# A change to a kernel

A Trainium2 kernel in Tile for eight cores. Each change is traced through the code before it is run; then its result is given, and at the end why.

## The inputs

From the reference program:

~~~python
D_MODEL = 1024
BATCH = 1
SEQ = 2048
DEPTH = 2
DEC_BATCH = 1
DEC_SEQ = 256
PAST_LEN = 128
N_MIXERS = 2
N_ATTN_LAYERS = (DEPTH + 1) // 2
N_FNET_LAYERS = DEPTH // 2
DA_HEADS = 8
DA_HEAD_DIM = D_MODEL // DA_HEADS // 2
DA_V_DIM = 2 * DA_HEAD_DIM
FN_GROUPS = 8
FN_GROUP_DIM = D_MODEL // FN_GROUPS
Q_BLOCK = 128
EPS = 1e-6
SUBLN_EPS = 1e-5
LAMBDA_STD = 0.1
kernel_name = "diffattn_fnet_interleaved_encoder"
_drawn_inputs = setup_float32
def setup_float32(seed: int = 0) -> dict:
    key = jax.random.key(0)
    ks = jax.random.split(key, 16)
    D = D_MODEL
    na, nf = N_ATTN_LAYERS, N_FNET_LAYERS
    nrm = jax.random.normal
    return {
        "x_prompt": nrm(ks[0], (BATCH, SEQ, D), jnp.float32),
        "x_sample": nrm(ks[1], (DEC_BATCH, DEC_SEQ, D), jnp.float32),
        "attn_norm": 1.0 + 0.01 * nrm(ks[2], (na, D), jnp.float32),
        "attn_w_in": nrm(ks[3], (na, D, 4 * D), jnp.float32) * D ** -0.5,
        "attn_lambda_q1": LAMBDA_STD * nrm(ks[4], (na, DA_HEAD_DIM), jnp.float32),
        "attn_lambda_k1": LAMBDA_STD * nrm(ks[5], (na, DA_HEAD_DIM), jnp.float32),
        "attn_lambda_q2": LAMBDA_STD * nrm(ks[6], (na, DA_HEAD_DIM), jnp.float32),
        "attn_lambda_k2": LAMBDA_STD * nrm(ks[7], (na, DA_HEAD_DIM), jnp.float32),
        "attn_subln": 1.0 + 0.01 * nrm(ks[8], (na, DA_V_DIM), jnp.float32),
        "attn_w_out": nrm(ks[9], (na, D, D), jnp.float32) * D ** -0.5,
        "fnet_norm": 1.0 + 0.01 * nrm(ks[10], (nf, D), jnp.float32),
        "fnet_w_in": nrm(ks[11], (nf, D, 2 * D), jnp.float32) * D ** -0.5,
        "fnet_w_out": nrm(ks[12], (nf, D, D), jnp.float32) * D ** -0.5,
        "final_norm": 1.0 + 0.01 * nrm(ks[13], (D,), jnp.float32),
    }
def setup_float32(seed=0):
    import zlib
    import numpy as np
    out = dict(_drawn_inputs(seed))
    spreads = {}
    factors = {'attn_norm': 5.878,
     'attn_lambda_k1': 3.78,
     'attn_lambda_q2': 3.988,
     'attn_subln': 8.0,
     'fnet_norm': 8.0,
     'final_norm': 5.483}
    for name, (base, spread) in spreads.items():
        noise = np.random.default_rng([zlib.crc32(name.encode()), seed]).standard_normal(out[name].shape)
        drawn = base * np.exp(spread * noise) if base else spread * noise
        out[name] = __import__('jax').numpy.asarray(drawn.astype(out[name].dtype))
    for name, factor in factors.items():
        out[name] = (out[name] * factor).astype(out[name].dtype)
    return out
def setup_inputs():
    return {k: jnp.asarray(v).astype(jnp.bfloat16) for k, v in setup_float32(0).items()}
~~~

## The kernel

This version passes the check below.

~~~python
import numpy as np
import concourse.bass as bass
from concourse import mybir
from concourse.libnrt import PhysicalAddress
from concourse.replica_groups import logical_to_physical_core_id, get_dma_mask_from_physical
F32, F16, BF = mybir.dt.float32, mybir.dt.float16, mybir.dt.bfloat16
ALU = mybir.AluOpType
AF = mybir.ActivationFunctionType
GROUPS = [list(range(8))]
S = 2048
SS = 256
T = S + SS
D = 1024
KT = 8
OWN = 288
def input_shard_spec():
    return {}
def _tables():
    k2 = np.arange(128)
    ang = 2 * np.pi * np.outer(k2, k2) / 128
    cs = np.concatenate([np.cos(ang), np.sin(ang)], 1) / 16.0
    csn = np.stack([cs, -cs], 1)
    s = np.arange(1024)
    m = np.arange(512)
    ae = 2 * np.pi * (np.outer(s, 2 * m) % 2048) / 2048
    ao = 2 * np.pi * (np.outer(s, 2 * m + 1) % 2048) / 2048
    df = np.stack([np.cos(ae), np.sin(ae), np.cos(ao), np.sin(ao)], 1) / 64.0
    df = df.reshape(8, 128, 4, 512).transpose(1, 0, 2, 3)
    ny = ((-1.0) ** np.arange(128) / 64.0).reshape(128, 1)
    s2 = np.arange(256)
    a2 = 2 * np.pi * (np.outer(s2, s2) % 256) / 256
    sc = 8.0 / np.sqrt(256.0 * 128.0)
    ds = np.stack([np.cos(a2), -np.sin(a2)], 1) * sc
    ds = ds.reshape(2, 128, 2, 256).transpose(1, 0, 2, 3)
    slopes = np.repeat((8.0 * 2.0 ** -(np.arange(8) + 1.0))[:, None], 128, 1)[:, :, None]
    f16 = lambda a: np.ascontiguousarray(a).astype(np.float16)
    return dict(csn=f16(csn), df=f16(df), ny=f16(ny), ds=f16(ds),
                slopes=np.ascontiguousarray(slopes).astype(np.float32),
                idh=np.eye(128, dtype=np.float16),
                m32=np.ascontiguousarray((np.arange(128)[:, None] % 32 == np.arange(128)[None, :] % 32) / 1024.0).astype(np.float32))
def kernel(tc, ins, outs):
    nc = tc.nc
    ENG = mybir.EngineType
    with tc.manual_schedule(engines={ENG.PE, ENG.DVE, ENG.Activation, ENG.SP, ENG.Pool}):
        _body(tc, ins, outs)
def _body(tc, ins, outs):
    nc = tc.nc
    from contextlib import ExitStack
    ENG = mybir.EngineType
    tb = {k: nc.inline_tensor(v, name="tab_" + k) for k, v in _tables().items()}
    PSUM = bass.MemoryType.PSUM
    xp, xs = ins["x_prompt"], ins["x_sample"]
    w_in = ins["attn_w_in"]
    pid_a = nc.scalar.partition_id()
    pid_g = nc.gpsimd.partition_id()
    def after(dma, inst, reason):
        tc.add_manual_dep(dma.ins, inst.ins.name, mybir.DependencyInfo(mybir.DependencyClass.Sync, mybir.DependencyReason.DATA), reason=reason)
    def opened(outs_, sems):
        x = tc.collective(replica_groups=GROUPS, shared_outs=outs_, sems=sems)
        return x, x.__enter__()
    def a2a(cc, k, dst, src):
        inc = cc.remote_dma_broadcast_einops(dst[:], src[:], remote_sem=cc.sems[k], rearrange="R P S F -> S P R F")
        cc.wait_inc(cc.sems[k], inc, acquire=[dst[:]])
    with ExitStack() as es, nc.allow_non_contiguous_dma(reason="small loads"):
        per = es.enter_context(tc.sbuf_pool(name="per", bufs=1))
        att = es.enter_context(tc.sbuf_pool(name="att", bufs=1))
        ones_bf = per.tile([128, 128], BF, name="ones_bf")
        nc.vector.memset(ones_bf[:], 1.0)
        ones_f = per.tile([128, 128], F32, name="ones_f")
        nc.vector.memset(ones_f[:], 1.0)
        nhalf = per.tile([128, 18], F32, name="nhalf")
        nc.vector.memset(nhalf[:], -0.5)
        epsx = per.tile([128, 1], F32, name="epsx")
        nc.vector.memset(epsx[:], 1e-6)
        idh = per.tile([128, 128], F16, name="idh")
        idb = per.tile([128, 128], BF, name="idb")
        qT = att.tile([128, T], F16, name="qT")
        kT = att.tile([128, T], F16, name="kT")
        V = att.tile([128, 18, 129], F16, name="V")
        zg = att.tile([128, 18, 128], F16, name="zg")
        bias = att.tile([128, 3968], F16, name="bias")
        xown = per.tile([128, KT, OWN], BF, name="xown")
        slope = per.tile([128, 1], F32, name="slope")
        neglam = per.tile([128, 1], F32, name="neglam")
        gsub = per.tile([128, 1], F32, name="gsub")
        gf = per.tile([128, KT], F32, name="gf")
        gab = per.tile([128, KT], BF, name="gab")
        gfb = per.tile([128, KT], BF, name="gfb")
        gsb = per.tile([128, 1], BF, name="gsb")
        lamv = per.tile([128, 4, 64], BF, name="lamv")
        rc = per.tile([128, 18], F32, name="rc")
        rch = per.tile([128, 18], F32, name="rch")
        rsS = per.tile([128, SS], F32, name="rsS")
        send1 = per.tile([128, 8, OWN], F16, name="send1")
        xw = es.enter_context(tc.sbuf_pool(name="xw", bufs=1))
        xT = xw.tile([128, KT, T], BF, name="xT")
        wg = xw.tile([128, KT, 4, 128], F16, name="wg")
        late = es.enter_context(tc.sbuf_pool(name="late", bufs=1, reuse_waits="tile"))
        wo = late.tile([128, KT, D], BF, name="wo")
        wo_src = ins["attn_w_out"][0].rearrange("(t p) c -> p t c", p=128)
        wi_src = ins["fnet_w_in"][0].rearrange("(t p) c -> p t c", p=128)
        with tc.tile_pool(name="aps", bufs=1, space=PSUM) as ap, tc.sbuf_pool(name="atw", bufs=1, reuse_waits="tile") as aw:
            big = lambda: ap.tile([128, 1024], F32, name="sp", bufs=3)
            bank = lambda shape=(128, 512), dt=F32: ap.tile(list(shape), dt, name="ob", bufs=2)
            rs = aw.tile([128, S], F32, name="rs")
            def load_w(eng, pid, j):
                wb = aw.tile([128, KT, 128], BF, name="wb%d" % j, tag="ost", bufs=2)
                eng.dma_start(out=wb[:], in_=w_in[0, :, bass.ds(pid * 128 + j * 1024, 128)].rearrange("(t p) c -> p t c", p=128))
                return wb
            wbs = {}
            nc.gpsimd.dma_start(out=slope[:], in_=tb["slopes"][bass.ds(pid_g, 1), :, :].rearrange("a p o -> (a p) o"))
            nc.scalar.dma_start(out=gab[:], in_=ins["attn_norm"][0].rearrange("(t p) -> p t", p=128))
            for j in (1, 0):
                wbs[j] = load_w(nc.scalar, pid_a, j)
            nc.scalar.preload_act_table_set("natural_log_exp_and_others")
            for o, n in ((0, 256), (256, 256), (512, 512), (1024, 512), (1536, 512)):
                nc.sync.dma_start(out=xT[:, :, o:o + n], in_=xp[0, o:o + n, :], transpose=True)
            pid_s = nc.sync.partition_id()
            wbs[2] = load_w(nc.sync, pid_s, 2)
            nc.sync.dma_start(out=xT[:, :, 2048:2304], in_=xs[0], transpose=True)
            wbs[3] = load_w(nc.sync, pid_s, 3)
            for i, nm in enumerate(("attn_lambda_q1", "attn_lambda_k1", "attn_lambda_q2", "attn_lambda_k2")):
                nc.sync.dma_start(out=lamv[:, i, :], in_=ins[nm][0:1, :].to_broadcast([128, 64]))
            nc.sync.dma_start(out=gsb[:], in_=ins["attn_subln"].rearrange("o p -> p o"))
            nc.sync.dma_start(out=idh[:], in_=tb["idh"][:])
            nc.sync.dma_start(out=gfb[:], in_=ins["fnet_norm"][0].rearrange("(t p) -> p t", p=128))
            bm = aw.tile([128, 2, 128], F16, name="bm", tag="y", bufs=2)
            nc.gpsimd.iota(bm[:, 0], pattern=[[-1, 128]], base=0, channel_multiplier=1, allow_small_or_imprecise_dtypes=True)
            nc.gpsimd.iota(bm[:, 1], pattern=[[1, 128]], base=0, channel_multiplier=-1, allow_small_or_imprecise_dtypes=True)
            nc.gpsimd.iota(bias[:, 0:1920], pattern=[[-1, 1920]], base=1920, channel_multiplier=1, allow_small_or_imprecise_dtypes=True)
            nc.gpsimd.iota(bias[:, 2048:3968], pattern=[[1, 1920]], base=128, channel_multiplier=-1, allow_small_or_imprecise_dtypes=True)
            nc.vector.tensor_tensor(bias[:, 1920:2048], bm[:, 0], bm[:, 1], op=ALU.max)
            nc.gpsimd.memset(V[:, :, 128:129], 1.0)
            warm = aw.tile([128, 512], BF, name="warm", tag="sqj", bufs=2)
            nc.vector.memset(warm[:], 0.0)
            wp = bank()
            for i in range(9):
                nc.tensor.matmul(wp[:], ones_bf[:], warm[:], start=True, stop=True)
            kq0, k2, k3 = big(), big(), big()
            kp = [kq0[:, 0:512], None, k2[:, 0:512], k3[:, 0:512]]
            qp0 = kq0[:, 512:1024]
            sqs = {}
            sss = {}
            def proj(out, j, o, n, ts=range(KT)):
                for t in ts:
                    nc.tensor.matmul(out, wg[:, t, j, :], xT[:, t, o:o + n], start=t == 0, stop=t == KT - 1)
            def fold_w(eng, j):
                eng.tensor_mul(wg[:, :, j, :], wbs[j][:], gab[:].unsqueeze(2).to_broadcast([128, KT, 128]))
            def squares(ci, o, n, tags=("pt", "pt")):
                if n == 512:
                    lo, hi = [aw.tile([128, 4, 512], BF, name="sq%d" % i, tag=tags[i], bufs=7 if tags[i] == "pt" else 3) for i in range(2)]
                else:
                    sq = aw.tile([128, KT, n], BF, name="sqS", tag="p", bufs=3)
                    lo, hi = sq[:, 0:4, :], sq[:, 4:8, :]
                nc.vector.tensor_mul(lo[:, 0:4, :], xT[:, 0:4, o:o + n], xT[:, 0:4, o:o + n])
                nc.scalar.activation(hi[:, 0:3, :], xT[:, 4:7, o:o + n], AF.Square)
                nc.gpsimd.tensor_mul(hi[:, 3, :], xT[:, 7, o:o + n], xT[:, 7, o:o + n])
                nc.vector.tensor_add(lo[:, 0:4, :], lo[:, 0:4, :], hi[:, 0:4, :])
                sqs[ci] = lo
            def rsqrt(out, ps):
                nc.scalar.activation(out, ps, AF.Ln, scale=1.0 / D, bias=epsx[:, 0:1])
                nc.scalar.activation(out, out, AF.Exp, scale=-0.5)
            def rstd(ci, n, out):
                ss = bank()
                for t in range(4):
                    nc.tensor.matmul(ss[:, :n], ones_bf[:], sqs[ci][:, t, :], start=t == 0, stop=t == 3)
                return lambda: rsqrt(out, ss[:, :n])
            def columns(b0, nb):
                sc = bank((128, 16))
                for b in range(nb):
                    ci, o = (b0 + b) // 4, 128 * ((b0 + b) % 4)
                    for t in range(4):
                        nc.tensor.matmul(sc[:, b:b + 1], sqs[ci][:, t, o:o + 128], ones_bf[:, 0:1], start=t == 0, stop=t == 3)
                def act():
                    rsqrt(rc[:, b0:b0 + nb], sc[:, :nb])
                    nc.gpsimd.tensor_scalar(rch[:, b0:b0 + nb], rc[:, b0:b0 + nb], scalar1=0.5, scalar2=None, op0=ALU.mult)
                return act
            def k_out(ci, ps, n=512, r=None):
                o = 512 * ci
                nc.vector.tensor_mul(kT[:, o:o + n], ps, rs[:, o:o + n] if r is None else r)
            def q_out(ci, ps, n=512, r=None):
                o = 512 * ci
                nc.vector.scalar_tensor_tensor(qT[:, o:o + n], ps, -1.0, rs[:, o:o + n] if r is None else r, op0=ALU.mult, op1=ALU.mult)
            rsl = lambda ci: rs[:, 512 * ci:512 * ci + 512]
            fold_w(nc.vector, 1)
            nc.vector.tensor_scalar(bias[:], bias[:], scalar1=slope[:, 0:1], scalar2=None, op0=ALU.mult)
            fold_w(nc.gpsimd, 0)
            for h in (0, 256):
                proj(kq0[:, h:h + 256], 1, h, 256)
                proj(kq0[:, 512 + h:768 + h], 0, h, 256)
            squares(0, 0, 512)
            act = rstd(0, 512, rsl(0))
            squares(1, 512, 512)
            act()
            kp[1] = bank()[:]
            proj(kp[1], 1, 512, 512)
            act = rstd(1, 512, rsl(1))
            k_out(0, kp[0])
            q_out(0, qp0)
            act()
            k_out(1, kp[1])
            squares(2, 1024, 512)
            proj(kp[2], 1, 1024, 512)
            qp1 = bank()[:]
            proj(qp1, 0, 512, 512)
            q_out(1, qp1)
            act = rstd(2, 512, rsl(2))
            squares(3, 1536, 512, ("pt", "p"))
            act()
            proj(kp[3], 1, 1536, 512)
            col = columns(0, 8)
            act3 = rstd(3, 512, rsl(3))
            col()
            fold_w(nc.vector, 2)
            k_out(2, kp[2])
            def scores(t, c):
                sps = [big(), big()]
                for h in (0, 512):
                    for m in range(2):
                        k0 = c * 1024 + h
                        nc.tensor.matmul(sps[m][:, h:h + 512], qT[64 * m:64 * m + 64, t * 128:t * 128 + 128],
                                         kT[64 * m:64 * m + 64, k0:k0 + 512], start=True, stop=True)
                return sps
            PT, OS, SB, MX, ost = {}, {}, {}, {}, {}
            groups = [[0, 1, 2, 3], [4, 5, 6, 7], [8, 9, 10], [16, 17], [11, 12, 13], [14], [15]]
            group_of = {t: g for g in groups for t in g}
            TAIL = (11, 14, 15)
            def ttr(t, c, m, sp):
                if t not in SB:
                    SB[t] = [aw.tile([128, 2048], F32, name="sb", bufs=4) for _ in range(2)]
                    MX[t] = aw.tile([128, 2, 2], F32, name="mx", bufs=4)
                mx = MX[t]
                bo = 1920 - 128 * t + c * 1024
                nc.vector.tensor_tensor_reduce(
                    out=SB[t][m][:, c * 1024:c * 1024 + 1024], in0=sp[:], in1=bias[:, bo:bo + 1024], scale=0.125,
                    scalar=3e38 if c == 0 else mx[:, m, 0:1], op0=ALU.add, op1=ALU.min, accum_out=mx[:, m, c:c + 1])
            def softmax(t, m, split=1):
                p = aw.tile([128, 2048], F16, name="p", bufs=3)
                pt = aw.tile([128, 16, 128], F16, name="pt", bufs=7)
                n = 2048 // split
                for i in range(split):
                    nc.scalar.activation(p[:, n * i:n * i + n], SB[t][m][:, n * i:n * i + n], AF.Exp, scale=-1.0, bias=MX[t][:, m, 1:2])
                    nc.sync.dma_start_transpose(out=pt[:, 16 // split * i:16 // split * (i + 1), :], in_=p[:, n * i:n * i + n])
                PT[t, m] = pt
            events = {}
            def later(n, f):
                events.setdefault(half[0] + n, []).append(f)
            half = [0]
            pend = []
            def evac(f):
                if False:
                    pend.append(f)
                else:
                    f()
            def vz_units(kind, blks):
                hold = {}
                nb, b0 = len(blks), blks[0]
                j = 2 if kind == "v" else 3
                def unit(i):
                    if i == 0:
                        hold["ps"] = bank((128, 2, 128))
                    b = blks[i]
                    for t in range(KT):
                        nc.tensor.matmul(hold["ps"][:, i, :], xT[:, t, b * 128:b * 128 + 128], wg[:, t, j, :], start=t == 0, stop=t == KT - 1)
                    if i == nb - 1:
                        evac(drain)
                def drain():
                    ps = hold["ps"]
                    if kind == "v":
                        nc.vector.tensor_mul(V[:, b0:b0 + nb, 0:128], ps[:, :nb], rc[:, b0:b0 + nb].unsqueeze(2).to_broadcast([128, nb, 128]))
                        return
                    raw = aw.tile([128, 2, 128], F32, name="raw", bufs=4)
                    nc.scalar.copy(raw[:, :nb], ps[:, :nb])
                    sc = rc[:, b0:b0 + nb].unsqueeze(2).to_broadcast([128, nb, 128])
                    th = aw.tile([128, 2, 128], F16, name="th", bufs=3)
                    for k in range(nb):
                        nc.scalar.activation(th[:, k], ps[:, k], AF.Tanh, scale=rch[:, b0 + k:b0 + k + 1])
                    def rest():
                        nc.gpsimd.tensor_mul(raw[:, :nb], raw[:, :nb], sc)
                        nc.gpsimd.tensor_mul(th[:, :nb], th[:, :nb], raw[:, :nb])
                        nc.gpsimd.tensor_add(zg[:, b0:b0 + nb], th[:, :nb], raw[:, :nb])
                    later(1, rest)
                return lambda: [unit(i) for i in range(nb)]
            def q_units(ci):
                def unit(h):
                    ps = bank((128, 256))
                    o = 512 * ci + 256 * h
                    proj(ps[:], 0, o, 256)
                    evac(lambda: nc.vector.scalar_tensor_tensor(qT[:, o:o + 256], ps[:], -1.0, rs[:, o:o + 256], op0=ALU.mult, op1=ALU.mult))
                return [lambda: unit(0), lambda: unit(1)]
            def sample_kq_units():
                def u2():
                    ps = bank((128, 256))
                    proj(ps[:], 1, 2048, 256)
                    evac(lambda: k_out(4, ps[:], 256, rsS[:]))
                def u3():
                    ps = bank((128, 256))
                    proj(ps[:], 0, 2048, 256)
                    evac(lambda: q_out(4, ps[:], 256, rsS[:]))
                return [u2, u3]
            def pv_units(t):
                def mk(m, k0):
                    def f():
                        if m == 0 and k0 == 0:
                            OS[t] = bank((128, 2, 129))
                        for kb in range(k0, k0 + 8):
                            nc.tensor.matmul(OS[t][:, m, :], PT[t, m][:, kb, :], V[:, kb, :], start=kb == 0, stop=kb == 15)
                        if m == 1 and k0 == 8:
                            pv_done(t)
                    return f
                return [mk(m, k0) for m in range(2) for k0 in (0, 8)]
            def pv_done(t):
                g = group_of[t]
                if t in (14, 15):
                    group_done(g, OS[t][:].unsqueeze(1))
                    return
                def drain():
                    if t == g[0]:
                        ost[g[0]] = aw.tile([128, 4, 2, 129], F32, name="ost", bufs=2)
                    nc.scalar.copy(ost[g[0]][:, t - g[0]], OS[t][:])
                    if t == g[-1]:
                        group_done(g, ost[g[0]])
                evac(drain)
            def group_done(g, O):
                n = len(g)
                hold = {}
                zb = zg[:, g[0]:g[0] + n]
                def c1():
                    r = aw.tile([128, 4, 2], F32, name="r", bufs=2)
                    nc.vector.reciprocal(r[:, :n], O[:, :n, :, 128])
                    nc.vector.tensor_scalar(r[:, :n, 1], r[:, :n, 1], scalar1=neglam[:, 0:1], scalar2=None, op0=ALU.mult)
                    dd = aw.tile([128, 4, 128], F32, name="dd", bufs=2)
                    if g[0] in TAIL:
                        for i in range(n):
                            nc.vector.tensor_scalar(dd[:, i], O[:, i, 0, 0:128], scalar1=r[:, i, 0:1], scalar2=None, op0=ALU.mult)
                        for i in range(n):
                            nc.vector.scalar_tensor_tensor(dd[:, i], O[:, i, 1, 0:128], r[:, i, 1:2], dd[:, i], op0=ALU.mult, op1=ALU.add)
                    else:
                        pr = aw.tile([128, 4, 2, 128], F32, name="pr", bufs=1)
                        nc.gpsimd.tensor_mul(pr[:, :n], O[:, :n, :, 0:128], r[:, :n].unsqueeze(3).to_broadcast([128, n, 2, 128]))
                        nc.gpsimd.tensor_add(dd[:, :n], pr[:, :n, 0], pr[:, :n, 1])
                        nc.gpsimd.tensor_mul(pr[:, :n, 0], dd[:, :n], dd[:, :n])
                        hold["pr"] = pr
                    hold["dd"] = dd
                def c2():
                    dd = hold["dd"]
                    st = aw.tile([128, 4], F32, name="st", bufs=2)
                    rr = aw.tile([128, 4], F32, name="rr", bufs=2)
                    y = aw.tile([128, 4, 128], F16, name="y", bufs=2)
                    hold["y"] = y
                    if g[0] in TAIL:
                        sqj = aw.tile([128, 128], F32, name="sqj", bufs=2)
                        for i in range(n):
                            nc.vector.tensor_tensor_reduce(out=sqj[:], in0=dd[:, i], in1=dd[:, i], scale=1.0 / 128, scalar=1e-5,
                                                           op0=ALU.mult, op1=ALU.add, accum_out=st[:, i:i + 1])
                    else:
                        nc.vector.tensor_reduce(st[:, :n], hold["pr"][:, :n, 0], axis=mybir.AxisListType.X, op=ALU.add)
                        nc.vector.tensor_scalar(st[:, :n], st[:, :n], scalar1=1.0 / 128, scalar2=1e-5, op0=ALU.mult, op1=ALU.add)
                    nc.gpsimd.tensor_tensor(rr[:, :n], st[:, :n], nhalf[:, :n], op=ALU.pow)
                    if g[0] in TAIL:
                        for i in range(n):
                            nc.vector.scalar_tensor_tensor(y[:, i], dd[:, i], rr[:, i:i + 1], zb[:, i], op0=ALU.mult, op1=ALU.mult)
                    else:
                        nc.gpsimd.tensor_mul(dd[:, :n], dd[:, :n], rr[:, :n].unsqueeze(2).to_broadcast([128, n, 128]))
                        nc.gpsimd.tensor_mul(y[:, :n], dd[:, :n], zb)
                def c3():
                    yp = bank((128, 4, 128), F16)
                    for i in range(n):
                        nc.tensor.transpose(yp[:, i], hold["y"][:, i], idh[:])
                    def drain():
                        if g[0] >= 16:
                            nc.scalar.activation(send1[:, :, 256:288], yp[:, 0:2].rearrange("p a (b c) -> p (a b) c", c=32), AF.Copy, scale=gsub[:, 0:1])
                        else:
                            half_, r0 = (0, g[0]) if g[0] < 8 else (128, g[0] - 8)
                            nc.scalar.activation(send1[:, r0:r0 + n, half_:half_ + 128], yp[:, :n], AF.Copy, scale=gsub[:, 0:1])
                    evac(drain)
                if g[0] in TAIL:
                    later(1, lambda: (c1(), c2()))
                    later(2, c3)
                else:
                    later(1, c1)
                    later(4, c2)
                    later(8, c3)
            def sample_scores():
                SB[16] = aw.tile([128, 2, 2, 256], F32, name="sbS", tag="sb", bufs=4)
                MX[16] = aw.tile([128, 2, 2], F32, name="mx", bufs=4)
                for t in (16, 17):
                    sp = big()
                    for m in range(2):
                        nc.tensor.matmul(sp[:, 512 * m:512 * m + 256], qT[64 * m:64 * m + 64, t * 128:t * 128 + 128],
                                         kT[64 * m:64 * m + 64, 2048:2304], start=True, stop=True)
                    for m in range(2):
                        bo = 1920 - 128 * (t - 16)
                        nc.vector.tensor_tensor_reduce(
                            out=SB[16][:, t - 16, m], in0=sp[:, 512 * m:512 * m + 256], in1=bias[:, bo:bo + 256], scale=0.125,
                            scalar=3e38, op0=ALU.add, op1=ALU.min, accum_out=MX[16][:, t - 16, m:m + 1])
            def sample_softmax():
                p = aw.tile([128, 2, 2, 256], F16, name="pS", tag="p", bufs=3)
                pt = aw.tile([128, 8, 128], F16, name="ptS", tag="pt", bufs=7)
                for t in range(2):
                    for m in range(2):
                        nc.scalar.activation(p[:, t, m], SB[16][:, t, m], AF.Exp, scale=-1.0, bias=MX[16][:, t, m:m + 1])
                nc.sync.dma_start_transpose(out=pt[:], in_=p[:].rearrange("p a b c -> p (a b c)"))
                PT[16] = pt
            def sample_pv_units():
                def mk(t):
                    def f():
                        OS[t] = bank((128, 2, 129))
                        for m in range(2):
                            for kb in range(2):
                                nc.tensor.matmul(OS[t][:, m, :], PT[16][:, 4 * (t - 16) + 2 * m + kb, :], V[:, 16 + kb, :], start=kb == 0, stop=kb == 1)
                        pv_done(t)
                    return f
                return [mk(16), mk(17)]
            vu = [vz_units("v", [b, b + 1]) for b in range(0, 18, 2)]
            zu = [vz_units("z", [b, b + 1]) for b in range(0, 18, 2)]
            others = vu + q_units(2) + zu[0:2] + sample_kq_units() + zu[2:4] + q_units(3) + zu[4:6] + zu[8:9] + zu[6:8]
            pvq = []
            def run(q, k):
                for _ in range(min(k, len(q))):
                    q.pop(0)()
            def lambdas():
                lj = aw.tile([128, 64], F32, name="lj", tag="sqj", bufs=2)
                ls = aw.tile([128, 2], F32, name="ls")
                for i in range(2):
                    nc.vector.tensor_tensor_reduce(out=lj[:], in0=lamv[:, 2 * i, :], in1=lamv[:, 2 * i + 1, :], scale=1.0, scalar=0.0,
                                                   op0=ALU.mult, op1=ALU.add, accum_out=ls[:, i:i + 1])
                nc.scalar.activation(ls[:], ls[:], AF.Exp)
                def neg():
                    nc.vector.tensor_tensor(neglam[:], ls[:, 1:2], ls[:, 0:1], op=ALU.subtract)
                    nc.vector.tensor_scalar(neglam[:], neglam[:], scalar1=-0.2, scalar2=None, op0=ALU.add)
                return neg
            def pair(t, c):
                sps = scores(t, c)
                return lambda: [ttr(t, c, m, sps[m]) for m in range(2)]
            tt = pair(0, 0)
            act3()
            tt()
            k_out(3, kp[3])
            columns(8, 8)()
            squares(4, 2048, 256)
            run(others, 1)
            pair(1, 0)()
            run(others, 1)
            rstd(4, 256, rsS[:])()
            columns(16, 2)()
            neg = lambdas()
            nc.scalar.preload_act_table_set("exp_and_others")
            fold_w(nc.gpsimd, 3)
            nc.gpsimd.tensor_copy(idb[:], idh[:])
            nc.gpsimd.tensor_copy(gf[:], gfb[:])
            nc.gpsimd.tensor_scalar(gsub[:], gsb[:], scalar1=0.4, scalar2=None, op0=ALU.mult)
            half[0] = 2
            order = [(0, 0), (1, 0), (0, 1), (1, 1)] + [(t, s) for t in range(2, 16) for s in range(2)]
            wsteps = [(wo, wo_src, i, slice(0, D)) for i in range(KT)]
            for t in range(1, 16):
                for s in range(2):
                    h = half[0]
                    tt = pair(*order[h])
                    for f in events.pop(h, ()):
                        f()
                    tt()
                    if t > 0:
                        softmax(t - 1, s)
                    late_, pend[:] = pend[:], []
                    for f in late_:
                        f()
                    if h == 21:
                        sample_softmax()
                    if h == 3:
                        neg()
                    if h == 19:
                        sample_scores()
                    if h == 16:
                        nc.gpsimd.tensor_copy(xown[:, :, 0:128], xT[:, :, bass.ds(pid_g * 128, 128)])
                        nc.gpsimd.tensor_copy(xown[:, :, 128:256], xT[:, :, bass.ds(pid_g * 128 + 1024, 128)])
                        nc.gpsimd.tensor_copy(xown[:, :, 256:288], xT[:, :, bass.ds(pid_g * 32 + 2048, 32)])
                    if s and t >= 2 and wsteps:
                        tl, src, i, cols = wsteps.pop(0)
                        nc.sync.dma_start(out=tl[:, i, cols], in_=src[:, i, cols])
                    if h == 29:
                        assert not others
                        wi = xw.tile([128, KT, 2 * D], BF, name="wi", tag="xT")
                    if h in (29, 30):
                        i = 2 * (h - 29)
                        nc.sync.dma_start(out=wi[:, i:i + 2, 0:D], in_=wi_src[:, i:i + 2, 0:D])
                    if t >= 3 and s == 0:
                        run(pv_units(t - 3), 4)
                    else:
                        run(others, {2: 2, 3: 2, 4: 2, 5: 3}.get(h, 2 if t in (5, 8) else 1))
                    if h == 23:
                        run(sample_pv_units(), 2)
                    half[0] += 1
            for f in pend:
                f()
            half[0] = 32
            softmax(15, 0, 2)
            softmax(15, 1, 2)
            for i in (4, 6):
                nc.sync.dma_start(out=wi[:, i:i + 2, 0:D], in_=wi_src[:, i:i + 2, 0:D])
            for t, ms in ((13, (0, 1)), (14, (0, 1)), (15, (0, 1))):
                for m in ms:
                    for f in events.pop(half[0], ()):
                        f()
                    run(pv_units(t)[2 * m:2 * m + 2], 2)
                    half[0] += 1
            recv1 = att.tile([128, 8, OWN], F16, name="recv1", tag="V")
            x1, c1 = opened([recv1[:]], 1)
            while events:
                for f in events.pop(half[0], ()):
                    f()
                half[0] += 1
            a2a(c1, 0, recv1, send1)
            x1.__exit__(None, None, None)
        _post(tc, ins, outs, es, locals())
def _post(tc, ins, outs, es, env):
    nc = tc.nc
    ENG = mybir.EngineType
    PSUM = bass.MemoryType.PSUM
    names = ("tb", "att", "xw", "late", "wo", "wi", "wi_src", "recv1", "xown", "gf", "ones_bf", "epsx", "nhalf", "idb", "after", "opened", "a2a")
    (tb, att, xw, late, wo, wi, wi_src, recv1, xown, gf, ones_bf, epsx, nhalf, idb, after, opened, a2a) = [env[k] for k in names]
    post = es.enter_context(tc.sbuf_pool(name="post", bufs=1, reuse_waits="tile"))
    dft = post.tile([128, 8, 4, 512], F16, name="dft")
    wf = post.tile([128, KT, D], BF, name="wf")
    csn = post.tile([128, 2, 256], F16, name="csn")
    ny = post.tile([128, 1], F16, name="ny")
    dsm = post.tile([128, 2, 2, 256], F16, name="dsm")
    m32 = post.tile([128, 128], F32, name="m32")
    x2 = post.tile([128, KT, OWN], F32, name="x2")
    x2p = post.tile([128, KT, OWN], BF, name="x2p")
    xg = xw.tile([128, KT, OWN], BF, name="xg", tag="wg")
    send2 = att.tile([128, 8, OWN], F16, name="send2", tag="qT")
    recv2 = att.tile([128, 8, OWN], F16, name="recv2", tag="kT")
    sz = att.tile([128, 8, OWN], F16, name="sz", tag="zg")
    pp = es.enter_context(tc.tile_pool(name="pps", bufs=1, space=PSUM))
    b1 = lambda shape=(128, 512): pp.tile(list(shape), F32, name="b1", bufs=4)
    b2 = lambda: pp.tile([128, 512], F32, name="b2", bufs=4)
    def parity(dst, src):
        return (dst[:, 0:256].rearrange("p (two h i) -> p two h i", two=2, h=2),
                src[:, 0:256].rearrange("p (h i two) -> p two h i", h=2, two=2))
    x2c, c2 = opened([recv2[:]], 1)
    ss = b2()
    for c in range(KT):
        ps = b1()
        for h in range(KT):
            mm = nc.tensor.matmul(ps[:, :OWN], wo[:, h, c * 128:(c + 1) * 128], recv1[:, h, :], start=h == 0, stop=h == KT - 1)
        if c == 0:
            for tl, nm in ((csn, "csn"), (ny, "ny"), (dsm, "ds"), (m32, "m32")):
                after(nc.sync.dma_start(out=tl[:], in_=tb[nm][:]), mm, "after the first exchange")
            nc.sync.dma_start(out=dft[:, :, 0, :], in_=tb["df"][:, :, 0, :])
            nc.sync.dma_start(out=dft[:, :, 1, :], in_=tb["df"][:, :, 1, :])
            for t in range(0, KT, 4):
                nc.sync.dma_start(out=wi[:, t:t + 4, D:2 * D], in_=wi_src[:, t:t + 4, D:2 * D])
            nc.sync.dma_start(out=dft[:, :, 2, :], in_=tb["df"][:, :, 2, :])
            nc.sync.dma_start(out=dft[:, :, 3, :], in_=tb["df"][:, :, 3, :])
        nc.vector.tensor_add(x2[:, c, :], ps[:, :OWN], xown[:, c, :])
        nc.scalar.activation(xg[:, c, :], x2[:, c, :], AF.Copy, scale=gf[:, c:c + 1])
        sq = post.tile([128, OWN], BF, name="sq2", bufs=3)
        nc.scalar.activation(sq[:], x2[:, c, :], AF.Square)
        if c >= 1:
            nc.tensor.matmul(ss[:, :OWN], ones_bf[:], sqp[:], start=c == 1, stop=False)
        sqp = sq
        o, i = parity(x2p[:, c], x2[:, c])
        for two in range(2):
            nc.gpsimd.tensor_copy(o[:, two], i[:, two])
        nc.gpsimd.tensor_copy(x2p[:, c, 256:288], x2[:, c, 256:288])
    lnp = post.tile([128, OWN], F32, name="lnp")
    r2 = post.tile([128, OWN], F32, name="r2")
    nc.scalar.preload_act_table_set("natural_log_exp_and_others")
    def proj(c):
        ps = b1()
        for t in range(KT):
            mm = nc.tensor.matmul(ps[:, :OWN], wi[:, t, c * 128:(c + 1) * 128], xg[:, t, :], start=t == 0, stop=t == KT - 1)
        return ps, mm
    ups = []
    for g in range(8):
        ups.append(proj(g)[0])
        if g == 0:
            nc.tensor.matmul(ss[:, :OWN], ones_bf[:], sqp[:], start=False, stop=True)
            nc.scalar.activation(lnp[:], ss[:, :OWN], AF.Ln, scale=1.0 / D, bias=epsx[:, 0:1])
            nc.scalar.activation(r2[:], lnp[:], AF.Exp, scale=-0.5)
            nc.scalar.preload_act_table_set("exp_and_others")
        nc.vector.tensor_mul(send2[:, g, :], ups[g][:, :OWN], r2[:])
    a2a(c2, 0, recv2, send2)
    x2c.__exit__(None, None, None)
    def zproj(g):
        ps, mm = proj(8 + g)
        zn = post.tile([128, OWN], F16, name="zn", bufs=3)
        nc.vector.tensor_mul(zn[:], ps[:, :OWN], r2[:])
        th = post.tile([128, OWN], F16, name="th", bufs=3)
        nc.scalar.activation(th[:], zn[:], AF.Tanh, scale=0.5)
        o, i = parity(sz[:, g], th)
        _, j = parity(sz[:, g], zn)
        nc.vector.scalar_tensor_tensor(o, i, 1.0, j, op0=ALU.add, op1=ALU.mult)
        nc.vector.scalar_tensor_tensor(sz[:, g, 256:288], th[:, 256:288], 1.0, zn[:, 256:288], op0=ALU.add, op1=ALU.mult)
    for g in range(3):
        zproj(g)
    s3e = post.tile([128, 8, 160], BF, name="s3e")
    s3o = post.tile([128, 8, 128], BF, name="s3o")
    r3e = post.tile([128, 8, 160], BF, name="r3e")
    r3o = post.tile([128, 8, 128], BF, name="r3o")
    XA = post.tile([128, 2, 8, 256], F16, name="XA")
    XS = post.tile([128, 2, 256], F16, name="XS")
    us = post.tile([128, 256], F16, name="us")
    q = post.tile([128, 2, 512], F32, name="q")
    x3c, c3 = opened([r3e[:], r3o[:]], 2)
    nc.gpsimd.tensor_copy(us[:].rearrange("p (r i) -> p r i", r=8), recv2[:, :, 256:288])
    def group_dft(f):
        for R in range(0, 8, 2):
            xa = b1((128, 2, 256))
            for i in range(2):
                mm = nc.tensor.matmul(xa[:, i, :], recv2[:, R + i, 0:128], csn[:, 0, :], start=True, stop=False, skip_group_check=True)
                nc.tensor.matmul(xa[:, i, :], recv2[:, R + i, 128:256], csn[:, f, :], start=False, stop=True, skip_group_check=True)
            if R % 4:
                nc.scalar.copy(XA[:, f, R:R + 2], xa[:])
            else:
                nc.vector.tensor_copy(XA[:, f, R:R + 2], xa[:])
        return mm
    def seq_dft(par, misc):
        Q = b1()
        P = b1()
        for R in range(8):
            nc.tensor.matmul(Q[:], XA[:, par, R, 128:256], dft[:, R, 2 * par + 1, :], start=R == 0, stop=R == 7)
        nc.scalar.copy(q[:, par, :], Q[:])
        for R in range(8):
            nc.tensor.matmul(P[:], XA[:, par, R, 0:128], dft[:, R, 2 * par, :], start=R == 0, stop=R == 7)
        dst = (s3e, s3o)[par]
        qv = q[:, par, :]
        v = lambda a: a.rearrange("p (r i) -> p r i", i=64)
        nc.vector.tensor_sub(dst[:, :, 0:64], v(P[:]), v(qv))
        if par == 0:
            nc.vector.tensor_copy(dst[:, 0, 64:65], misc[:, 256:257])
            nc.vector.tensor_add(dst[:, 0, 65:128], P[:, 511:448:-1], qv[:, 511:448:-1])
            nc.vector.tensor_add(dst[:, 1:8, 64:128], v(P[:, 448:0:-1]), v(qv[:, 448:0:-1]))
        else:
            nc.vector.tensor_add(dst[:, :, 64:128], v(P[:, 511::-1]), v(qv[:, 511::-1]))
    mm = group_dft(0)
    for h in range(2):
        dd = nc.sync.dma_start(out=wf[:, 4 * h:4 * h + 4, :], in_=ins["fnet_w_out"][0].rearrange("(t p) c -> p t c", p=128)[:, 4 * h:4 * h + 4, :])
        after(dd, mm, "after the second exchange")
    xa = b1((128, 2, 256))
    for f in range(2):
        nc.tensor.matmul(xa[:, f, :], us[:, 128 * f:128 * f + 128], csn[:, 0, :], start=True, stop=True, skip_group_check=True)
    nc.scalar.copy(XS[:], xa[:])
    zproj(3)
    misc = b1()
    n = 0
    for t in range(2):
        for j in range(2):
            nc.tensor.matmul(misc[:, 0:256], XS[:, t, 128 * j:128 * j + 128], dsm[:, t, j, :], start=n == 0, stop=n == 3)
            n += 1
    for R in range(8):
        nc.tensor.matmul(misc[:, 256:257], XA[:, 0, R, 0:128], ny[:], start=R == 0, stop=R == 7, skip_group_check=True)
    nc.scalar.copy(s3e[:, :, 128:160], misc[:, 0:256].rearrange("p (r i) -> p r i", r=8))
    seq_dft(0, misc)
    a2a(c3, 0, r3e, s3e)
    for g in range(4, 8):
        zproj(g)
    group_dft(1)
    seq_dft(1, None)
    a2a(c3, 1, r3o, s3o)
    x3c.__exit__(None, None, None)
    gz = att.tile([128, 8, OWN], BF, name="gz", tag="qT")
    Y = att.tile([128, 2, D], BF, name="Y", tag="bias")
    YS = post.tile([128, 256], BF, name="YS")
    wbuf = late.tile([128, 8, D], BF, name="wbuf", tag="wo")
    xbuf = xw.tile([128, 8, D], BF, name="xbuf", tag="xT")
    GS = post.tile([128, 8, 256], BF, name="GS")
    fins = []
    fg = post.tile([128, D], BF, name="fg")
    nc.sync.dma_start(out=fg[:], in_=ins["final_norm"][None, :].to_broadcast([128, D]))
    fgS = post.tile([128, 256], BF, name="fgS")
    for j in range(4):
        nc.sync.dma_start(out=fgS[32 * j:32 * j + 32, :], in_=ins["final_norm"][None, 256 * j:256 * j + 256].to_broadcast([32, 256]))
    def residual(i):
        pair = [b2(), b2()]
        for c in range(KT):
            nc.tensor.matmul(pair[c // 4][:, c % 4 * 128:c % 4 * 128 + 128], x2p[:, c, 128 * i:128 * i + 128], idb[:], start=c % 4 == 0, stop=False, skip_group_check=True)
        fins.append(pair)
    def gate(lo, n, r3, c0):
        for h in range(2):
            nc.vector.tensor_mul(gz[:, 4 * h:4 * h + 4, lo:lo + n], r3[:, 4 * h:4 * h + 4, c0:c0 + n], sz[:, 4 * h:4 * h + 4, lo:lo + n])
    sts = [post.tile([128, 3], F32, name="fst%d" % i) for i in range(3)]
    def final_mm(i):
        ps = fins[i]
        for h in range(2):
            for g in range(8):
                nc.tensor.matmul(ps[h][:], gz[:, g, 128 * i:128 * i + 128], wf[:, g, h * 512:h * 512 + 512],
                                 start=False, stop=g == 7, skip_group_check=True)
            junk = post.tile([128, 512], BF, name="junk", bufs=2)
            nc.scalar.activation(junk[:], ps[h][:], AF.Square, accum_out=sts[i][:, h:h + 1])
    def final_norm(i):
        ps, st = fins[i], sts[i]
        nc.vector.tensor_add(st[:, 0:1], st[:, 0:1], st[:, 1:2])
        nc.vector.tensor_scalar(st[:, 0:1], st[:, 0:1], scalar1=1.0 / D, scalar2=1e-6, op0=ALU.mult, op1=ALU.add)
        nc.gpsimd.tensor_tensor(st[:, 2:3], st[:, 0:1], nhalf[:, 0:1], op=ALU.pow)
        for h in range(2):
            nc.vector.scalar_tensor_tensor(Y[:, i, 512 * h:512 * h + 512], ps[h][:], st[:, 2:3], fg[:, 512 * h:512 * h + 512], op0=ALU.mult, op1=ALU.mult)
    pS = [None]
    def sample_mm():
        ps = b1()
        pS[0] = ps
        for j in range(4):
            for c in range(2):
                nc.tensor.matmul(ps[32 * j:32 * j + 32, 128 * c:128 * c + 128], x2p[:, 2 * j + c, 256:288], idb[:], start=c == 0, stop=False,
                                 skip_group_check=True, tile_position=(0, 32 * j))
        for g in range(8):
            for j in range(4):
                nc.tensor.matmul(ps[32 * j:32 * j + 32, 0:256], gz[:, g, 256:288], wf[:, g, 256 * j:256 * j + 256], start=False, stop=g == 7,
                                 skip_group_check=True, tile_position=(0, 32 * j))
        junk = post.tile([128, 512], BF, name="junk", bufs=2)
        nc.scalar.activation(junk[:, 0:256], ps[:, 0:256], AF.Square, accum_out=sts[2][:, 0:1])
    def sample_norm():
        ps, st = pS[0], sts[2]
        nc.tensor.matmul(ps[:, 384:385], m32[:], st[:, 0:1], start=True, stop=True, skip_group_check=True)
        nc.vector.tensor_scalar(st[:, 1:2], ps[:, 384:385], scalar1=1e-6, scalar2=None, op0=ALU.add)
        nc.gpsimd.tensor_tensor(st[:, 2:3], st[:, 1:2], nhalf[:, 0:1], op=ALU.pow)
        nc.vector.scalar_tensor_tensor(YS[:], ps[:, 0:256], st[:, 2:3], fgS[:], op0=ALU.mult, op1=ALU.mult)
    parts = [(Y[:, 0, :], wbuf), (YS[:], GS), (Y[:, 1, :], xbuf)]
    whole = [wbuf, GS, xbuf]
    x4c, c4 = opened([w[:] for w in whole], 6)
    def send(k):
        src, G = parts[k]
        for arm in tc.SwitchCoreId([ENG.Pool], n=128):
            rank = arm.logical % 8
            node = int(arm) // 128
            phys = lambda r: logical_to_physical_core_id(arm.logical - rank + r, node)
            if rank != 0:
                dst = phys(0)
                pa = PhysicalAddress.from_phys(dst, node_id=node)
                c4.remote_dma(G[:, rank, :], src, remote_sem=c4.sems[2 * k + rank // 4], pid=pa.pnc, routing_id=pa.rid,
                              dma_engine_mask=get_dma_mask_from_physical(arm.pa.phys, dst))
            else:
                if k == 0:
                    c4.wait_entry_barrier(synchronizes=[w[:] for w in whole])
                for i, rs_ in enumerate((range(1, 4), range(4, 8))):
                    c4.wait_inc(c4.sems[2 * k + i], sum(bin(get_dma_mask_from_physical(phys(r), arm.pa.phys)).count("1") for r in rs_), acquire=[G[:, rs_[0]:rs_[-1] + 1, :]])
    residual(0)
    residual(1)
    gate(0, 128, r3e, 0)
    gate(256, 32, r3e, 128)
    final_mm(0)
    sample_mm()
    gate(128, 128, r3o, 0)
    final_norm(0)
    send(0)
    sample_norm()
    send(1)
    final_mm(1)
    final_norm(1)
    send(2)
    x4c.__exit__(None, None, None)
    op = outs[0][0].rearrange("(h r i two) d -> two h i r d", h=2, r=8, two=2)
    osm = outs[1][0].rearrange("(r t) (j c) -> j t r c", r=8, j=4)
    with tc.If(nc.sync.partition_id() == 0):
        for k in range(3):
            src, G = parts[k]
            for r0, r1 in ((0, 1), (1, 4), (4, 8)):
                if k == 1:
                    for j in range(4):
                        v = slice(32 * j, 32 * j + 32)
                        nc.sync.dma_start(out=osm[j, :, r0:r1, :], in_=G[v, r0:r1, :] if r0 else YS[v].unsqueeze(1))
                else:
                    for h in range(2):
                        v = slice(64 * h, 64 * h + 64)
                        nc.sync.dma_start(out=op[k // 2, h, :, r0:r1, :], in_=G[v, r0:r1, :] if r0 else Y[v, k // 2, :].unsqueeze(1))
~~~

## The check

Each version is built for the chip and then run in the instruction-level simulator with its race detector on. The run must end, and the outputs must be finite and agree with the reference within bounds. A version can fail by a data race, a semaphore race, a deadlock, NaN or inf, wrong values, a read of memory that it has not written, or a refusal by the build. The simulator fills memory that was never written with NaN and refuses most reads of bytes that still belong to an earlier tile. Tile gives a tile its slot at its first write; tiles of one tag take their slots in the order in which the code first writes them, while other ready work may be reordered; a deadlock over slots is found when the kernel is built. The race detector takes semaphore waits and drains, with what follows from them, as order. Queue order serves between TensorE's matmuls and transposes, except in the row-tile case below; on another engine it does not order a compute instruction's write after an earlier compute instruction's read, whatever the distance. It also counts as data races, when nothing orders them, two engines on one PSUM bank and 32-partition quadrant, reads included; two matmuls from different row tiles of one tiling mode into one bank and quadrant; and two Pool instructions in which different Q7 cores both read or both write the same 16 partitions, the cores being counted from each operand's start partition. A wait on an engine's compute instruction covers its earlier compute instructions. Most reads of SBUF or PSUM bytes last written under another tensor's name are refused, padding included.

## Change 1, to the kernel above

~~~diff
--- before.py
+++ after.py
@@ -124,7 +124,7 @@
             nc.sync.dma_start(out=gsb[:], in_=ins["attn_subln"].rearrange("o p -> p o"))
             nc.sync.dma_start(out=idh[:], in_=tb["idh"][:])
             nc.sync.dma_start(out=gfb[:], in_=ins["fnet_norm"][0].rearrange("(t p) -> p t", p=128))
-            bm = aw.tile([128, 2, 128], F16, name="bm", tag="y", bufs=2)
+            bm = aw.tile([128, 2, 128], F16, name="bm", tag="y", bufs=4)
             nc.gpsimd.iota(bm[:, 0], pattern=[[-1, 128]], base=0, channel_multiplier=1, allow_small_or_imprecise_dtypes=True)
             nc.gpsimd.iota(bm[:, 1], pattern=[[1, 128]], base=0, channel_multiplier=-1, allow_small_or_imprecise_dtypes=True)
             nc.gpsimd.iota(bias[:, 0:1920], pattern=[[-1, 1920]], base=1920, channel_multiplier=1, allow_small_or_imprecise_dtypes=True)
@@ -222,9 +222,10 @@
                                          kT[64 * m:64 * m + 64, k0:k0 + 512], start=True, stop=True)
                 return sps
             PT, OS, SB, MX, ost = {}, {}, {}, {}, {}
-            groups = [[0, 1, 2, 3], [4, 5, 6, 7], [8, 9, 10], [16, 17], [11, 12, 13], [14], [15]]
+            groups = [[0, 1, 2, 3], [4, 5, 6, 7], [8, 9, 10], [16, 17], [11, 12], [13], [14], [15]]
             group_of = {t: g for g in groups for t in g}
-            TAIL = (11, 14, 15)
+            TAIL = (13, 14, 15)
+            tail = {}
             def ttr(t, c, m, sp):
                 if t not in SB:
                     SB[t] = [aw.tile([128, 2048], F32, name="sb", bufs=4) for _ in range(2)]
@@ -242,6 +243,22 @@
                     nc.scalar.activation(p[:, n * i:n * i + n], SB[t][m][:, n * i:n * i + n], AF.Exp, scale=-1.0, bias=MX[t][:, m, 1:2])
                     nc.sync.dma_start_transpose(out=pt[:, 16 // split * i:16 // split * (i + 1), :], in_=p[:, n * i:n * i + n])
                 PT[t, m] = pt
+            def exps(t, m, pieces):
+                p = aw.tile([128, 2048], F16, name="p", bufs=3)
+                n = 2048 // pieces
+                for i in range(pieces):
+                    nc.scalar.activation(p[:, n * i:n * i + n], SB[t][m][:, n * i:n * i + n], AF.Exp, scale=-1.0, bias=MX[t][:, m, 1:2])
+                pt = aw.tile([128, 16, 128], F16, name="pt", bufs=7)
+                PT[t, m] = pt
+                tp = []
+                def turn(i):
+                    if not tp:
+                        tp.append(ap.tile([128, 16, 128], F16, name="sp", bufs=3))
+                    b = slice(16 // pieces * i, 16 // pieces * (i + 1))
+                    for kb in range(b.start, b.stop):
+                        nc.tensor.transpose(tp[0][:, kb, :], p[:, 128 * kb:128 * kb + 128], idh[:])
+                    nc.vector.tensor_copy(pt[:, b, :], tp[0][:, b, :])
+                return turn
             events = {}
             def later(n, f):
                 events.setdefault(half[0] + n, []).append(f)
@@ -311,7 +328,7 @@
                 return [mk(m, k0) for m in range(2) for k0 in (0, 8)]
             def pv_done(t):
                 g = group_of[t]
-                if t in (14, 15):
+                if t in TAIL:
                     group_done(g, OS[t][:].unsqueeze(1))
                     return
                 def drain():
@@ -346,7 +363,7 @@
                     dd = hold["dd"]
                     st = aw.tile([128, 4], F32, name="st", bufs=2)
                     rr = aw.tile([128, 4], F32, name="rr", bufs=2)
-                    y = aw.tile([128, 4, 128], F16, name="y", bufs=2)
+                    y = aw.tile([128, 4, 128], F16, name="y", bufs=4)
                     hold["y"] = y
                     if g[0] in TAIL:
                         sqj = aw.tile([128, 128], F32, name="sqj", bufs=2)
@@ -364,7 +381,7 @@
                         nc.gpsimd.tensor_mul(dd[:, :n], dd[:, :n], rr[:, :n].unsqueeze(2).to_broadcast([128, n, 128]))
                         nc.gpsimd.tensor_mul(y[:, :n], dd[:, :n], zb)
                 def c3():
-                    yp = bank((128, 4, 128), F16)
+                    yp = bank((128, 4, 128), F16) if half[0] < 32 else ap.tile([128, 16, 128], F16, name="sp", bufs=3)
                     for i in range(n):
                         nc.tensor.transpose(yp[:, i], hold["y"][:, i], idh[:])
                     def drain():
@@ -375,8 +392,7 @@
                             nc.scalar.activation(send1[:, r0:r0 + n, half_:half_ + 128], yp[:, :n], AF.Copy, scale=gsub[:, 0:1])
                     evac(drain)
                 if g[0] in TAIL:
-                    later(1, lambda: (c1(), c2()))
-                    later(2, c3)
+                    tail[g[0]] = (lambda: (c1(), c2()), c3)
                 else:
                     later(1, c1)
                     later(4, c2)
@@ -460,7 +476,9 @@
                     for f in events.pop(h, ()):
                         f()
                     tt()
-                    if t > 0:
+                    if h == 31:
+                        turn14 = exps(14, 1, 2)
+                    else:
                         softmax(t - 1, s)
                     late_, pend[:] = pend[:], []
                     for f in late_:
@@ -481,9 +499,6 @@
                     if h == 29:
                         assert not others
                         wi = xw.tile([128, KT, 2 * D], BF, name="wi", tag="xT")
-                    if h in (29, 30):
-                        i = 2 * (h - 29)
-                        nc.sync.dma_start(out=wi[:, i:i + 2, 0:D], in_=wi_src[:, i:i + 2, 0:D])
                     if t >= 3 and s == 0:
                         run(pv_units(t - 3), 4)
                     else:
@@ -494,22 +509,42 @@
             for f in pend:
                 f()
             half[0] = 32
-            softmax(15, 0, 2)
-            softmax(15, 1, 2)
-            for i in (4, 6):
+            turn0 = exps(15, 0, 2)
+            turn1 = exps(15, 1, 4)
+            for i in (0, 2, 4, 6):
                 nc.sync.dma_start(out=wi[:, i:i + 2, 0:D], in_=wi_src[:, i:i + 2, 0:D])
-            for t, ms in ((13, (0, 1)), (14, (0, 1)), (15, (0, 1))):
-                for m in ms:
+            def step(n=1):
+                for _ in range(n):
                     for f in events.pop(half[0], ()):
                         f()
-                    run(pv_units(t)[2 * m:2 * m + 2], 2)
                     half[0] += 1
+            run(pv_units(13), 4)
+            step()
+            turn14(0)
+            turn14(1)
+            tail[13][0]()
+            u14, u15 = pv_units(14), pv_units(15)
+            run(u14, 2)
+            step()
+            turn0(0)
+            turn0(1)
+            run(u14, 2)
+            run(u15, 2)
+            for i in range(4):
+                turn1(i)
+                if i == 1:
+                    run(u15, 1)
+                    step(2)
+            tail[14][0]()
+            tail[13][1]()
+            run(u15, 1)
+            tail[15][0]()
+            while events:
+                step()
+            tail[14][1]()
             recv1 = att.tile([128, 8, OWN], F16, name="recv1", tag="V")
             x1, c1 = opened([recv1[:]], 1)
-            while events:
-                for f in events.pop(half[0], ()):
-                    f()
-                half[0] += 1
+            tail[15][1]()
             a2a(c1, 0, recv1, send1)
             x1.__exit__(None, None, None)
         _post(tc, ins, outs, es, locals())
~~~

### Trace

1. The hunks in order:
 - Tag "y" goes from 2 to 4 buffers, at `bm` and in `c2`.
 - Groups become `[11, 12], [13], [14], [15]`, `TAIL = (13, 14, 15)`, and `tail` is a new dict.
 - New `exps` does the Exp pieces on ScalarE into tag "p". Its `turn` does PE transposes into a PSUM tile of tag "sp" and a VectorE copy into tag "pt".
 - `pv_done` sends 13 straight to `group_done`.
 - `c3` takes its `yp` from "sp" once `half[0] >= 32`.
 - TAIL groups store their closures instead of calling `later`.
 - h=31 calls `exps(14, 1, 2)`.
 - The `wi` loads at h=29 and 30 move after the loop.
 - The ending is rewritten around `step`.

2. SBUF space, since "y" grows by 2 x 1024 bytes per partition.
 - `per`, with small tiles at 32 bytes: 12,576. `att`: 4608+4608+4672+4608+7936 = 26,432. `xw`: 36,864+8,192 = 45,056. `late`: 16,384. Sum 100,448.
 - `atw`: rs 8192, ost 2x4128 = 8256, y 4096, sqj 2x1024 = 2048, pt 7x4096 = 28,672, p 12,288, sb 4x8192 = 32,768, mx 128, raw 4096, th 1536, r 64, dd 4096, pr 4096, st, rr and ls 160. Sum 110,496.
 - Total 210,944. The Trainium skill (SBUF) gives about 208 KiB usable. It fits with about 2,000 left. This is tight, and any reserve not printed is not counted.

3. PSUM space. `ap.tile([128, 16, 128], F16, name="sp", bufs=3)` is 4096 bytes, exactly the size of `big()`. "sp" stays at 6 banks and "ob" at 2, 8 in all. In `tp[0]`, kb 0..7 lie in the first bank and kb 8..15 in the second, so no single transpose crosses a bank.

4. Legality of `nc.tensor.transpose(tp[0][:, kb, :], p[:, 128 * kb:128 * kb + 128], idh[:])`. Input, identity and output are all fp16. The skill's PSUM page says that a 2-byte transpose writes whole 4-byte words in pairs. Each output run is 128 elements at a 256-byte multiple, so every pair is aligned. A transpose clears the bank's written-bits, but nothing accumulates in these "sp" tiles. VectorE reads fp16 from PSUM and writes SBUF, which is legal.

5. Is the layout the same as that of the DMA transpose? pt[k, kb, q] must equal p[q, 128*kb + k], because PV uses `PT[t, m][:, kb, :]` as lhsT with `V[:, kb, :]`. A transpose of block kb puts the 128 keys on the partitions and q along the free axis. It matches.

6. Can PE and VectorE meet in one bank? In `turn1`, 4 pieces give blocks 0..3, 4..7, 8..11 and 12..15. Piece 1 writes the bank from which piece 0 is being copied. The bytes differ but the tensor is the same, and the dependency tracker serializes two engines on a same-bank pair within a tensor. Nothing overlaps.

7. "p" slots. First writes run (14,0), (14,1), (15,0), (15,1) with 3 buffers. (15,1) takes the slot of (14,0), whose reader is the DMA transpose issued at h=30. That depends on earlier ScalarE work. The live set is (14,1), (15,0), (15,1), exactly three. No cycle.

8. "pt" slots, 7 buffers. Counting back seven: (14,1) takes (11,0), (15,0) takes (11,1), (15,1) takes (12,0). PV 11 ran at t=14 (h=28) and PV 12 at t=15 (h=30), both ahead on PE. The writers change from SP to VectorE, but code order equals first-write order.

9. Events by number.
 - PV 10 is at h=26, so group 8 has c1 at 27, c2 at 30, c3 at 34.
 - The sample group is done at 23: c1 24, c2 27, c3 31, where `half[0]` is 31 and `yp` is a bank.
 - PV 12 is at 30, so group 11 has c1 31, c2 34, c3 38.
 - After the loop: first `step()` 32, second 33, `step(2)` 34 and 35. `while events` pops 36, 37, 38 and empties. No key below the counter remains, so the loop ends.

10. "sp" order after the loop's scores: tp14, tp0, tp1, yp8, yp13, yp11, yp14, yp15.
 - tp14 takes a slot of scores (15,0). tp0 and tp1 take those of (15,1). All were consumed by `ttr` earlier on VectorE.
 - yp8 is written between turn1(1) and turn1(2). Could it need tp1's own slot? It takes tp14's, whose last copy came in `turn14(1)`. It closes.
 - yp13 takes tp0's, yp11 takes tp1's after turn1(3), yp14 takes yp8's, yp15 takes yp13's. The last two wait on ScalarE drains, which stand earlier in that queue.

11. "ob" order: OS[12], yp16, OS[13], OS[14], OS[15]. OS[13] waits for the ScalarE copy of OS[12]. OS[15] needs OS[13] free, and `tail[13][0]()` reads it on VectorE before `run(u15, 2)`. Moving `yp` to "sp" keeps it from wanting a third bank while OS[14] and OS[15] are held. No deadlock.

12. "y" and "dd".
 - y first writes: y16 (27), y8 (30), y13, y11 (34), y14, y15. With 4 slots y14 takes y16's, read at c3 in h=31. y15 takes y8's, read at 34. y13 and y11 take those of groups 0 and 4.
 - dd: dd11 (h=31), dd13, dd14, dd15 with 2 slots. dd14 waits for c2 of group 11, which `step(2)` issues before `tail[14][0]()`. dd15 waits for dd13, finished in its c2.
 - `pr` has one buffer: pr8 ends at c2 in 30, pr11 begins at 31. It closes.

13. Do the PV units have their operands? `u15` runs m=0 after turn0(0..1). Its third unit, blocks 0..7, runs after turn1(1), and its last after turn1(3). `u14` m=1 runs after turn14(1). m=0 of 14 waits for its DMA. Every block is written first.

14. Group 11 now takes the Pool path. Its `O` is `ost`, in SBUF, so Pool touches no PSUM. Group 13 takes the VectorE path on OS[13]. `scalar_tensor_tensor` has one PSUM tensor, and `dd` is in SBUF. Send rows: 11..12 go to 3..4, 13 to 5, 14 to 6, 15 to 7. All of `send1` is still filled before `a2a`.

15. `wi`: `for i in (0, 2, 4, 6)` covers all eight t for columns 0:D, and `_post` loads D:2*D. The tile takes the xT slot at its first DMA, after all xT readers (`assert not others`, `xown` at h=16). The removed DMAs carried no wait that others used.

16. `recv1` takes V's slot after the last PV. `tail[15][1]` uses y15, `idh`, `gsub` and `send1`, not V. Tail transposes on SP became fewer and there is still one stream.

17. Weighing: no fault was found. The riskiest new access is yp8 entering "sp" between pieces of `turn1`. It is closed by `turn14(1)`, which frees its slot beforehand. What remains is the SBUF margin of about 2,000 bytes. The forecast is a pass.

Verdict before the run: it passes the check (chance of passing: 84 in 100).

### Result

The version passed the check.

## Why change 1 passed

A near version deadlocked:

~~~text
concourse.bass_interp.DeadlockException: Deadlock detected!
Tile ob_2050 (needed by I-2051, InstMatmult from kernel.py::386) is waiting for a slot of tag 'ob' (without tag= or offset=, a tile's tag is its name) of pool 'aps' (bufs=2); all of that tag's slots are held by ob_1962, ob_2014.
Tile y_2057 (needed by I-2062, InstTensorTensor from kernel.py::382) is waiting for a slot of tag 'y' (without tag= or offset=, a tile's tag is its name) of pool 'atw' (bufs=2); all of that tag's slots are held by y_1810, y_1957.
If the tiles on a line above must be live at the same time, raise bufs= for their tag or give some of them another tag.
[cut]
~~~

From that version to this one:

~~~diff
--- before.py
+++ after.py
@@ -125,5 +125,5 @@
             nc.sync.dma_start(out=idh[:], in_=tb["idh"][:])
             nc.sync.dma_start(out=gfb[:], in_=ins["fnet_norm"][0].rearrange("(t p) -> p t", p=128))
-            bm = aw.tile([128, 2, 128], F16, name="bm", tag="y", bufs=2)
+            bm = aw.tile([128, 2, 128], F16, name="bm", tag="y", bufs=4)
             nc.gpsimd.iota(bm[:, 0], pattern=[[-1, 128]], base=0, channel_multiplier=1, allow_small_or_imprecise_dtypes=True)
             nc.gpsimd.iota(bm[:, 1], pattern=[[1, 128]], base=0, channel_multiplier=-1, allow_small_or_imprecise_dtypes=True)
@@ -364,5 +364,5 @@
                     st = aw.tile([128, 4], F32, name="st", bufs=2)
                     rr = aw.tile([128, 4], F32, name="rr", bufs=2)
-                    y = aw.tile([128, 4, 128], F16, name="y", bufs=2)
+                    y = aw.tile([128, 4, 128], F16, name="y", bufs=4)
                     hold["y"] = y
                     if g[0] in TAIL:
@@ -382,5 +382,5 @@
                         nc.gpsimd.tensor_mul(y[:, :n], dd[:, :n], zb)
                 def c3():
-                    yp = bank((128, 4, 128), F16)
+                    yp = bank((128, 4, 128), F16) if half[0] < 32 else ap.tile([128, 16, 128], F16, name="sp", bufs=3)
                     for i in range(n):
                         nc.tensor.transpose(yp[:, i], hold["y"][:, i], idh[:])
~~~

The place most likely to break is `c3` of group 8, popped at `half[0]` 34 between `turn1(1)` and `turn1(2)`. Its `yp` comes from "sp" there, by `if half[0] < 32 else ap.tile([128, 16, 128], F16, name="sp", bufs=3)`. A slot it can take, that of the tile `turn14` used, was last read by the copy in `turn14(1)`, which is earlier on VectorE.

The near version took it from `bank`. Its message says `ob_2050` waits while `ob_1962` and `ob_2014` hold both "ob" slots; these are likely OS[14] and OS[15]. OS[14] is freed by c1 in `tail[14][0]()`, behind the copies of `turn1(2)` and `turn1(3)` on VectorE. Those copies need PE transposes queued after group 8's, which wait for `ob_2050`. OS[15] still lacks its last PV unit, also later on PE. That is a cycle.

The "y" line is a second symptom. `y_2057` is likely group 11's y, held up by `y_1810` (group 8, awaiting those transposes) and `y_1957` (group 13, awaiting `tail[13][1]()`). Four buffers remove that wait. By this reading four "y" buffers alone would leave the "ob" cycle; not run. The rule is that a tile's first write waits for a free slot of its tag; it comes from the message, the queue order from the code.

On a chip. No chip run of this version is shown, and a pass in the simulator leaves that open.

The trace in hindsight. Steps 10 and 11 decided it: yp8 gets "sp" space because `turn14(1)` has finished with its slot, and "ob" is not asked for "a third bank while OS[14] and OS[15] are held", which is the near version's fault. Step 11 did not follow the cycle through the `turn1` copies. Recounted: 100,448 + 110,496 = 210,944 bytes, leaving about 2,000 of about 208 KiB; the pass settles that space doubt. The event numbers 34 and 38 also come out as written, and so do the rotations for "pt", "p", "sp" and "y" if slots are taken in turn. Step 12's pairing of dd14 with group 11 assumes slots rotate, which the printed lines do not fix; dd13's slot would serve as well.

To carry over. When transposes in PSUM with VectorE copies are put between PV steps, check each new PSUM tile on the PE queue: whether the reader that frees its slot stands on VectorE behind copies that need later PE work.
